# A change to a kernel

A Trainium2 kernel in Tile for eight cores. Each change is traced through the code before it is run; then its result is given, and at the end why.

## The inputs

From the reference program:

~~~python
D_MODEL = 1024
BATCH = 1
SEQ = 512
DEPTH = 2
DEC_BATCH = 1
DEC_SEQ = 256
PAST_LEN = 128
N_META = 16
BLOCK = 128
WINDOW = 128
N_HEADS = 8
N_KV_HEADS = 2
GQA_GROUP = N_HEADS // N_KV_HEADS
HEAD_DIM = 64
Q_DIM = N_HEADS * HEAD_DIM
KV_DIM = N_KV_HEADS * HEAD_DIM
POOL_DIM = D_MODEL // 2
POOL_WINDOWS = (2, 4, 8, 16)
N_POOL_GROUPS = len(POOL_WINDOWS)
POOL_GROUP = POOL_DIM // N_POOL_GROUPS
IN_DIM = Q_DIM + 2 * KV_DIM + POOL_DIM
MIX_DIM = Q_DIM + POOL_DIM
N_FOURIER_GROUPS = 4
FOURIER_GROUP = D_MODEL // N_FOURIER_GROUPS
D_FF = 2816
N_EVEN = (DEPTH + 1) // 2
N_ODD = DEPTH // 2
EPS = 1e-6
NEG_INF = -1e30
kernel_name = "hybrid_bidir_swa_pool_fnet_encoder"
_drawn_inputs = setup_float32
def setup_float32(seed: int = 0) -> dict:
    key = jax.random.key(0)
    ks = jax.random.split(key, 20)
    f32 = jnp.float32
    def nrm(k, shape, scale):
        return jax.random.normal(k, shape, f32) * scale
    def gain(k, shape):
        return 1.0 + 0.02 * jax.random.normal(k, shape, f32)
    return {
        "x_prompt": nrm(ks[0], (BATCH, SEQ, D_MODEL), 1.0),
        "x_sample": nrm(ks[1], (DEC_BATCH, DEC_SEQ, D_MODEL), 1.0),
        "meta_tokens": nrm(ks[2], (N_META, D_MODEL), 1.0),
        "norm_ffn1": gain(ks[3], (DEPTH, D_MODEL)),
        "ffn1_w_gate": nrm(ks[4], (DEPTH, D_MODEL, D_FF), D_MODEL ** -0.5),
        "ffn1_w_up": nrm(ks[5], (DEPTH, D_MODEL, D_FF), D_MODEL ** -0.5),
        "ffn1_w_down": nrm(ks[6], (DEPTH, D_FF, D_MODEL), D_FF ** -0.5),
        "norm_mix": gain(ks[7], (DEPTH, D_MODEL)),
        "w_in_ap": nrm(ks[8], (N_EVEN, D_MODEL, IN_DIM), D_MODEL ** -0.5),
        "attn_sink": nrm(ks[9], (N_EVEN, N_HEADS), 0.5),
        "pool_w": nrm(ks[10], (N_EVEN, N_POOL_GROUPS, POOL_GROUP, POOL_GROUP), POOL_GROUP ** -0.5),
        "pool_scale": gain(ks[11], (N_EVEN, POOL_DIM)),
        "w_out_ap": nrm(ks[12], (N_EVEN, MIX_DIM, D_MODEL), MIX_DIM ** -0.5),
        "w_out_fourier": nrm(ks[13], (N_ODD, D_MODEL, D_MODEL), D_MODEL ** -0.5),
        "norm_ffn2": gain(ks[14], (DEPTH, D_MODEL)),
        "ffn2_w_gate": nrm(ks[15], (DEPTH, D_MODEL, D_FF), D_MODEL ** -0.5),
        "ffn2_w_up": nrm(ks[16], (DEPTH, D_MODEL, D_FF), D_MODEL ** -0.5),
        "ffn2_w_down": nrm(ks[17], (DEPTH, D_FF, D_MODEL), D_FF ** -0.5),
        "norm_final": gain(ks[18], (D_MODEL,)),
    }
def setup_float32(seed=0):
    import zlib
    import numpy as np
    out = dict(_drawn_inputs(seed))
    spreads = {}
    factors = {'norm_ffn1': 5.222,
     'norm_mix': 3.657,
     'attn_sink': 60.352,
     'pool_scale': 5.024,
     'norm_ffn2': 6.078,
     'norm_final': 8.391}
    for name, (base, spread) in spreads.items():
        noise = np.random.default_rng([zlib.crc32(name.encode()), seed]).standard_normal(out[name].shape)
        drawn = base * np.exp(spread * noise) if base else spread * noise
        out[name] = __import__('jax').numpy.asarray(drawn.astype(out[name].dtype))
    for name, factor in factors.items():
        out[name] = (out[name] * factor).astype(out[name].dtype)
    return out
def setup_inputs():
    return {k: jnp.asarray(v).astype(jnp.bfloat16) for k, v in setup_float32(0).items()}
~~~

## The kernel

This version passes the check below. Lines that stand in the diff are not repeated here, as marked.

~~~python
import math
import ml_dtypes
import numpy as np
import concourse.bass as bass
import concourse.tile as tile
from concourse import mybir
BF = mybir.dt.bfloat16
F32 = mybir.dt.float32
I32 = mybir.dt.int32
AF = mybir.ActivationFunctionType
ALU = mybir.AluOpType
ALL = ("core_a", "core_b", "hbm")
GROUPS = [list(range(8))]
EPS = 1e-6
D = 1024
FF = 352
MT = [(0, 128), (128, 128), (256, 96)]
CH = [
    dict(name="P1", seq=0, pos=0, T=256, tiles=[(0, 128), (128, 128)]),
    dict(name="P2", seq=0, pos=256, T=272, tiles=[(0, 128), (128, 128), (256, 16)]),
    dict(name="S", seq=1, pos=0, T=272, tiles=[(0, 128), (128, 128), (256, 16)]),
]
SEQS = [528, 272]
SEQ_TILES = [[(128 * i, min(128, L - 128 * i)) for i in range((L + 127) // 128)] for L in SEQS]
def input_shard_spec():
    return {
        "ffn1_w_gate": (None, None, ALL),
        "ffn1_w_up": (None, None, ALL),
        "ffn1_w_down": (None, ALL, None),
        "ffn2_w_gate": (None, None, ALL),
        "ffn2_w_up": (None, None, ALL),
        "ffn2_w_down": (None, ALL, None),
        "norm_mix": (None, ALL),
        "norm_ffn2": (None, ALL),
        "norm_final": (ALL,),
        "attn_sink": (None, ALL),
        "pool_w": (None, ("core_a", "core_b"), "hbm", None),
        "pool_scale": (None, ("core_a", "core_b")),
        "w_out_fourier": (None, None, ALL),
    }
def _bf(a):
    return np.ascontiguousarray(np.asarray(a, dtype=np.float64).astype(np.float32).astype(ml_dtypes.bfloat16))
def _dft(n, rows, cols, scale, fn):
    k = (np.outer(rows, cols) % n).astype(np.float64)
    return fn(2 * np.pi * k / n) * scale
# ... lines 46 to 57 stand in the diff
    c["dftf"] = _bf(np.stack([cf, sf]).transpose(2, 0, 1, 3))
    for s, L in enumerate(SEQS):
        nt = len(SEQ_TILES[s])
        t = np.zeros((128, nt, 2, L))
        for i, (o, n) in enumerate(SEQ_TILES[s]):
            t[:n, i, 0] = _dft(L, np.arange(o, o + n), np.arange(L), L ** -0.5, np.cos)
            t[:n, i, 1] = -_dft(L, np.arange(o, o + n), np.arange(L), L ** -0.5, np.sin)
        c["dftl%d" % s] = _bf(t)
    nt = sum(len(x) for x in SEQ_TILES)
    pb = np.zeros((8, 128, nt, 144))
    for r in range(8):
        w = (2, 4, 8, 16)[r // 2]
        j = 0
        for s, L in enumerate(SEQS):
            B = np.zeros((L, L))
            for t in range(L):
                lo, hi = max(t - w // 2, 0), min(t + w - w // 2, L)
                B[lo:hi, t] = 1.0 / (hi - lo)
                B[t, t] -= 1.0
            for o, n in SEQ_TILES[s]:
                for q in range(144):
                    t = o - 8 + q
                    if 0 <= t < L:
                        pb[r, :n, j, q] = B[o : o + n, t]
                j += 1
    c["poolb"] = _bf(pb)
    return c
def kernel(tc, ins, outs):
    nc = tc.nc
    cst = {k: nc.inline_tensor(v, name="kc_" + k) for k, v in _consts().items()}
    pools = []
    def pool(name, bufs, psum=False):
        cm = tc.psum_pool(name=name, bufs=bufs) if psum else tc.sbuf_pool(name=name, bufs=bufs)
        pools.append(cm)
        return cm.__enter__()
    P = pool("persist", 1)
    X = pool("xload", 3)
    W = pool("work", 3)
    W2 = pool("work2", 2)
# ... lines 97 to 104 stand in the diff
        t = P.tile(shape, dt, name=name, tag=tag, bufs=3) if tag else P.tile(shape, dt, name=name)
        dma(t[:], src, eng)
        return t
    def x_rows(ch, off, n):
        src = ins["x_prompt"] if ch["seq"] == 0 else ins["x_sample"]
        a = ch["pos"] + off
        parts = []
        if a < 16:
            parts.append((0, 16 - a, ins["meta_tokens"][a:16, :]))
            parts.append((16 - a, n - (16 - a), src[0, 0 : a + n - 16, :]))
        else:
            parts.append((0, n, src[0, a - 16 : a - 16 + n, :]))
        return parts
    xt = {}
    def load_x(ci):
# ... lines 120 to 126 stand in the diff
        k = (f, l)
        if which == "g":
            wg[k] = load("wg%d%d" % k, [128, 8, FF], BF, ins["ffn%d_w_gate" % f][l].rearrange("(k p) f -> p k f", p=128), tag="wg")
        elif which == "u":
            wu[k] = load("wu%d%d" % k, [128, 8, FF], BF, ins["ffn%d_w_up" % f][l].rearrange("(k p) f -> p k f", p=128), tag="wu")
        else:
            t = P.tile([128, 3, D], BF, name="wd%d%d" % k, tag="wd", bufs=3)
            src = ins["ffn%d_w_down" % f][l]
# ... lines 135 to 162 stand in the diff
    nc.vector.memset(ones8[:], 1.0 / D)
    hb = [P.tile([128, 8, c["T"]], BF, name="hb" + c["name"]) for c in CH]
    own = [P.tile([128, c["T"]], BF, name="own" + c["name"]) for c in CH]
    row = [P.tile([1, c["T"]], BF, name="row" + c["name"]) for c in CH]
    rows = [P.tile([8, c["T"]], BF, name="rows" + c["name"]) for c in CH]
    send = [P.tile([128, 8, c["T"]], BF, name="send" + c["name"]) for c in CH]
    recv = [P.tile([128, 8, c["T"]], BF, name="recv" + c["name"]) for c in CH]
    h = [P.tile([128, c["T"]], F32, name="h" + c["name"]) for c in CH]
    rbc = [None] * 3
    rtok = [None] * 3
    def newton(v, out, n, tag):
        sh = W2.tile([128, n], I32, name="nsh", tag="nsh" + tag)
        nc.vector.tensor_single_scalar(sh[:], v[:].bitcast(I32), 1, op=ALU.logical_shift_right)
        y = W2.tile([128, n], F32, name="ny", tag="ny" + tag)
        nc.vector.tensor_scalar(y[:].bitcast(I32), sh[:], -1.0, float(0x5F3759DF), op0=ALU.mult, op1=ALU.add)
        for it in range(2):
            a = W2.tile([128, n], F32, name="na", tag="na" + tag)
            nc.vector.tensor_tensor(a[:], y[:], y[:], op=ALU.mult)
            b = W2.tile([128, n], F32, name="nb", tag="nb" + tag)
            nc.vector.scalar_tensor_tensor(b[:], in0=a[:], scalar=-0.5, in1=v[:], op0=ALU.mult, op1=ALU.mult)
            if it == 1:
                y2 = out
            else:
                y2 = W2.tile([128, n], F32, name="ny2", tag="ny2" + tag)
# ... lines 187 to 216 stand in the diff
            cc.wait_inc(cc.sems[0], inc, acquire=[recv[ci][:]])
    def exchange_ag(ci):
        with tc.collective(replica_groups=GROUPS, shared_outs=[hb[ci][:], rows[ci][:]], sems=2, stream="c%d" % ci) as cc:
            inc = cc.remote_dma_broadcast_einops(hb[ci][:], own[ci][:], remote_sem=cc.sems[0], repeat="R p f -> S p R f")
# ... lines 221 to 305 stand in the diff
    w_loc = P.tile([128, D], BF, name="w_loc")
    w_pg = P.tile([128, D], BF, name="w_pg")
# ... lines 308 to 314 stand in the diff
    poolb = P.tile([128, 8, 144], BF, name="poolb")
    sbufs = [P.tile([128, 385], F32, name="s_%d" % i) for i in range(3)]
    def load_mixer():
        wi = ins["w_in_ap"][0]
        offs = [pid_s * 64, (pid_s // 4) * 64 + 512, (pid_s // 4) * 64 + 640, pid_s * 64 + 768]
        for q in range(4):
            dma(w_in[:, :, 64 * q : 64 * q + 64], wi[:, bass.ds(offs[q], 64)].rearrange("(k p) f -> p k f", p=128))
        wo = ins["w_out_ap"][0]
        dma(w_loc[0:64, :], wo[bass.ds(pid_s * 64, 64), :])
# ... lines 324 to 342 stand in the diff
            nc.scalar.copy(w_loc[64:128, 512 * hf : 512 * hf + 512], pw[64:128, :])
    qT = [P.tile([64, L], BF, name="qT%d" % s) for s, L in enumerate(SEQS)]
# ... lines 345 to 414 stand in the diff
        for m in range(8):
            pd = PD.tile([128, 512], F32, name="pso", tag="pd")
            nc.tensor.matmul(pd[:, :T], w_loc[:, 128 * m : 128 * m + 128], mixT[s][:, pos : pos + T], start=True, stop=True)
            if m % 2:
                nc.vector.tensor_copy(send[ci][:, m, :], pd[:, :T])
            else:
                nc.scalar.copy(send[ci][:, m, :], pd[:, :T])
        exchange_rs(ci)
    wf = P.tile([128, 8, 128], BF, name="wf")
    dftf = P.tile([128, 2, 2, 256], BF, name="dftf")
    dftl = [P.tile([128, len(SEQ_TILES[s]), 2, L], BF, name="dftl%d" % s) for s, L in enumerate(SEQS)]
    wcs = P.tile([128, 8, 256], BF, name="wcs")
    ftok = [[P.tile([128, 256], BF, name="ft%d_%d" % (s, i)) for i in range(len(SEQ_TILES[s]))] for s in range(2)]
    def load_fourier():
        dma(wf[:], ins["w_out_fourier"][0].rearrange("(k p) f -> p k f", p=128))
        dma(dftf[:], cst["dftf"][:, :, :, :])
        for s in range(2):
            dma(dftl[s][:], cst["dftl%d" % s][:, :, :, :])
    def prep_fourier():
        wv = wf[:].rearrange("p (g k) f -> p g k f", k=2)
        ov = wcs[:].rearrange("p (g m) f -> p g m f", m=2)
        for cs in range(2):
            for m in range(2):
                pw = PD.tile([128, 4, 128], F32, name="pwf", tag="pd")
                for k in range(2):
                    nc.tensor.matmul(pw[:], dftf[:, cs, k, 128 * m : 128 * m + 128], wv[:, :, k, :], start=k == 0, stop=k == 1)
                nc.scalar.copy(ov[:, :, m, 128 * cs : 128 * cs + 128], pw[:])
# ... lines 442 to 453 stand in the diff
        pf = PD.tile([128, 512], F32, name="pf2", tag="pd")
        nt = len(SEQ_TILES[s])
        for i, (o, n) in enumerate(SEQ_TILES[s]):
            for cs in range(2):
                nc.tensor.matmul(pf[:, :T], ftok[s][i][:n, 128 * cs : 128 * cs + 128], dftl[s][:n, i, cs, pos : pos + T], start=i == 0 and cs == 0, stop=i == nt - 1 and cs == 1)
# ... lines 459 to 532 stand in the diff
~~~

## The check

Each version is built for the chip and then run in the instruction-level simulator with its race detector on. The run must end, and the outputs must be finite and agree with the reference within bounds. A version can fail by a data race, a semaphore race, a deadlock, NaN or inf, wrong values, a read of memory that it has not written, or a refusal by the build. The simulator fills memory that was never written with NaN and refuses most reads of bytes that still belong to an earlier tile. Tile gives a tile its slot at its first write; tiles of one tag take their slots in the order in which the code first writes them, while other ready work may be reordered; a deadlock over slots is found when the kernel is built. The race detector takes semaphore waits and drains, with what follows from them, as order. Queue order serves between TensorE's matmuls and transposes, except in the row-tile case below; on another engine it does not order a compute instruction's write after an earlier compute instruction's read, whatever the distance. It also counts as data races, when nothing orders them, two engines on one PSUM bank and 32-partition quadrant, reads included; two matmuls from different row tiles of one tiling mode into one bank and quadrant; and two Pool instructions in which different Q7 cores both read or both write the same 16 partitions, the cores being counted from each operand's start partition. A wait on an engine's compute instruction covers its earlier compute instructions. Most reads of SBUF or PSUM bytes last written under another tensor's name are refused, padding included.

## Change 1, to the kernel above

~~~diff
--- before.py
+++ after.py
@@ -46,12 +46,11 @@
 def _consts():
     c = {}
     c["ident"] = _bf(np.eye(128))
-    c["ident32"] = np.eye(128, dtype=np.float32)
     p = np.arange(128)[:, None]
     col = np.arange(384)[None, :]
     dist = np.abs(p + 128 - col)
     c["ndist"] = _bf(np.where(dist <= 128, -dist.astype(np.float64), -1e36))
-    c["slopes"] = np.ascontiguousarray(np.tile((2.0 ** -(np.arange(8) + 1.0))[None, :], (128, 1)).astype(np.float32))
+    c["slopes"] = np.ascontiguousarray(np.tile((2.0 ** -(np.arange(8) + 1.0))[:, None, None], (1, 128, 1)).astype(np.float32))
     fr = np.arange(256)
     cf = _dft(256, fr, fr, 1.0 / 16.0, np.cos).reshape(2, 128, 256)
     sf = _dft(256, fr, fr, 1.0 / 16.0, np.sin).reshape(2, 128, 256)
@@ -97,8 +96,6 @@
     PG = pool("pg", 2, True)
     PD = pool("pd", 3, True)
     PM = pool("pm", 1, True)
-    pid_s = nc.sync.partition_id()
-    pid_v = nc.vector.partition_id()
     def dma(out, in_, eng=None):
         return (eng or nc.sync).dma_start(out=out, in_=in_)
     def load(name, shape, dt, src, eng=None, tag=None):
@@ -120,7 +117,7 @@
         for ti, (o, n) in enumerate(CH[ci]["tiles"]):
             t = X.tile([128, D], BF, name="xt", tag="xt", bufs=5)
             for p0, pn, src in x_rows(CH[ci], o, n):
-                dma(t[p0 : p0 + pn, :], src, nc.scalar)
+                dma(t[p0 : p0 + pn, :], src)
             xt[ci, ti] = t
     wg, wu, wd = {}, {}, {}
     def load_w(f, l, which):
@@ -135,28 +132,27 @@
             dma(t[:, 0:2, :], src[0:256, :].rearrange("(k p) f -> p k f", p=128))
             dma(t[0:96, 2, :], src[256:352, :])
             wd[k] = t
-    def column(name, src1d):
-        a = P.tile([128, 1], BF, name=name + "b")
-        dma(a[:], src1d.rearrange("(p o) -> p o", o=1), nc.gpsimd)
-        b = P.tile([128, 1], F32, name=name)
-        nc.gpsimd.tensor_copy(b[:], a[:])
-        return b
+    ident = P.tile([128, 128], BF, name="ident")
+    grow = P.tile([16, 128], BF, name="grow")
+    gcol = P.tile([128, 16], F32, name="gcol")
+    grow1 = P.tile([1, 128], BF, name="grow1")
+    gcol1 = P.tile([128, 1], F32, name="gcol1")
+    G_MIX, G_F2, G_FIN, G_PS = [8, 9], [10, 11], 12, 13
     load_x(0)
-    g0bc = P.tile([128, D], BF, name="g0bc")
-    dma(g0bc[:], ins["norm_ffn1"][0:1, :].broadcast_to([128, D]))
-    ident = load("ident", [128, 128], BF, cst["ident"][:, :])
+    dma(ident[:], cst["ident"][:, :])
+    nc.gpsimd.memset(grow[:], 0.0)
+    nc.gpsimd.dma_start(out=grow[0:8, :], in_=ins["norm_ffn1"][0].rearrange("(k p) -> k p", p=128))
+    nc.gpsimd.dma_start(out=grow[8:10, :], in_=ins["norm_mix"][:, :])
+    nc.gpsimd.dma_start(out=grow[10:12, :], in_=ins["norm_ffn2"][:, :])
+    nc.gpsimd.dma_start(out=grow[12:13, :], in_=ins["norm_final"][:].rearrange("(o p) -> o p", o=1))
+    nc.gpsimd.dma_start(out=grow[13:14, :], in_=ins["pool_scale"][:, :])
     load_w(1, 0, "g")
     load_w(1, 0, "u")
+    load_w(1, 0, "d")
     load_x(1)
     load_x(2)
-    load_w(1, 0, "d")
-    ident32 = load("ident32", [128, 128], F32, cst["ident32"][:, :])
-    g_mix = [column("gmix%d" % l, ins["norm_mix"][l, :]) for l in range(2)]
-    g_f2 = [column("gf2%d" % l, ins["norm_ffn2"][l, :]) for l in range(2)]
-    pid_g = nc.gpsimd.partition_id()
-    g_f1 = column("gf11", ins["norm_ffn1"][1, bass.ds(pid_g * 128, 128)])
-    g_fin = column("gfin", ins["norm_final"][:])
-    pscale = column("pscale", ins["pool_scale"][0, :])
+    pid_s = nc.sync.partition_id()
+    pid_p = nc.tensor.partition_id()
     ones = P.tile([128, 1], BF, name="ones")
     nc.vector.memset(ones[:], 1.0)
     ones8 = P.tile([8, 1], BF, name="ones8")
@@ -187,30 +183,46 @@
             nc.vector.scalar_tensor_tensor(y2[:], in0=b[:], scalar=1.5, in1=y[:], op0=ALU.add, op1=ALU.mult)
             y = y2
         return out
-    def prologue(ci):
-        ch = CH[ci]
+    def prep_gains():
+        ps = PM.tile([128, 16], BF, name="psg0", tag="pm")
+        nc.tensor.transpose(ps[:], grow[:], ident[:16, :16])
+        nc.vector.tensor_copy(gcol[:], ps[:])
+    def pro_stats(ci):
+        ch = CH[ci]
+        nt = len(ch["tiles"])
+        v = W.tile([128, 3], F32, name="v", tag="v")
+        nc.vector.memset(v[:], 1.0)
+        ss = W.tile([128, 3], F32, name="ss0", tag="ss0")
         for ti, (o, n) in enumerate(ch["tiles"]):
             x = xt[ci, ti]
-            ss = W.tile([128, 1], F32, name="ss0", tag="ss0")
-            junk = W2.tile([128, D], BF, name="junk", tag="junk", bufs=1)
-            nc.scalar.activation(junk[:n, :], x[:n, :], AF.Square, accum_out=ss[:n, :])
-            v = W.tile([128, 1], F32, name="v0", tag="v0")
-            if n < 128:
-                nc.vector.memset(v[:], 1.0)
-            nc.vector.tensor_scalar(v[:n, :], ss[:n, :], 1.0 / D, EPS, op0=ALU.mult, op1=ALU.add)
-            r = W.tile([128, 1], F32, name="r0", tag="r0")
-            newton(v, r, 1, "p")
-            xn = W2.tile([128, D], BF, name="xn", tag="xn")
-            nc.vector.scalar_tensor_tensor(xn[:n, :], in0=x[:n, :], scalar=r[:n, :], in1=g0bc[:n, :], op0=ALU.mult, op1=ALU.mult)
+            junk = W2.tile([128, D], BF, name="junk", tag="junk")
+            if ci == 0 and ti == 1:
+                nc.vector.tensor_tensor_reduce(junk[:n, :], x[:n, :], x[:n, :], 1.0, 0.0, ALU.mult, ALU.add, ss[:n, ti : ti + 1])
+            else:
+                nc.scalar.activation(junk[:n, :], x[:n, :], AF.Square, accum_out=ss[:n, ti : ti + 1])
+        full = sum(1 for _, n in ch["tiles"] if n == 128)
+        nc.vector.tensor_scalar(v[:, :full], ss[:, :full], 1.0 / D, EPS, op0=ALU.mult, op1=ALU.add)
+        if full < nt:
+            n = ch["tiles"][-1][1]
+            nc.vector.tensor_scalar(v[:n, full:nt], ss[:n, full:nt], 1.0 / D, EPS, op0=ALU.mult, op1=ALU.add)
+        finish_stats(ci, v)
+    def pro_transpose(ci):
+        ch = CH[ci]
+        for ti, (o, n) in enumerate(ch["tiles"]):
+            x = xt[ci, ti]
             ps = PD.tile([128, 8, 128], BF, name="pst", tag="pd")
             for k in range(8):
-                nc.tensor.transpose(ps[:, k, :n], xn[:n, 128 * k : 128 * k + 128], ident[:n, :n])
-            (nc.scalar.copy if ti % 2 else nc.vector.tensor_copy)(hb[ci][:, :, o : o + n], ps[:, :, :n])
-            xs = W.tile([128, 128], BF, name="xs", tag="xs")
-            nc.vector.tensor_copy(xs[:n, :], x[:n, bass.ds(pid_v * 128, 128)])
-            ps2 = PM.tile([128, 128], BF, name="pst2", tag="pm")
-            nc.tensor.transpose(ps2[:, :n], xs[:n, :], ident[:n, :n])
-            nc.scalar.copy(h[ci][:, o : o + n], ps2[:, :n])
+                nc.tensor.transpose(ps[:, k, :n], x[:n, 128 * k : 128 * k + 128], ident[:n, :n])
+            ka = 5
+            nc.vector.tensor_tensor(hb[ci][:, 0:ka, o : o + n], ps[:, 0:ka, :n], gcol[:, 0:ka].unsqueeze(2).broadcast_to([128, ka, n]), op=ALU.mult)
+            for k in range(ka, 8):
+                nc.scalar.activation(hb[ci][:, k, o : o + n], ps[:, k, :n], AF.Copy, scale=gcol[:, k : k + 1])
+    def pro_resid(ci):
+        ch = CH[ci]
+        ps2 = PM.tile([128, 512], BF, name="pst2", tag="pm")
+        for ti, (o, n) in enumerate(ch["tiles"]):
+            nc.tensor.transpose(ps2[:, o : o + n], xt[ci, ti][:n, bass.ds(pid_p * 128, 128)], ident[:n, :n])
+        nc.scalar.copy(h[ci][:], ps2[:, : ch["T"]])
     def exchange_rs(ci):
         with tc.collective(replica_groups=GROUPS, shared_outs=[recv[ci][:]], sems=1, stream="c%d" % ci) as cc:
             inc = cc.remote_dma_broadcast_einops(recv[ci][:], send[ci][:], remote_sem=cc.sems[0], rearrange="R p S f -> S p R f")
@@ -221,85 +233,118 @@
             inc2 = cc.remote_dma_broadcast_einops(rows[ci][:], row[ci][:], remote_sem=cc.sems[1], repeat="R p f -> S (R p) f")
             cc.wait_inc(cc.sems[0], inc, acquire=[hb[ci][:]])
             cc.wait_inc(cc.sems[1], inc2, acquire=[rows[ci][:]])
-    def publish(ci, gain):
+    def publish1(ci, gain):
         T = CH[ci]["T"]
-        nc.vector.tensor_scalar(own[ci][:], h[ci][:], gain[:], None, op0=ALU.mult)
         sq = W.tile([128, 272], BF, name="sq", tag="sq")
         nc.scalar.activation(sq[:, :T], h[ci][:], AF.Square)
+        nc.vector.tensor_scalar(own[ci][:], h[ci][:], gain, None, op0=ALU.mult)
+        return sq
+    def publish2(ci, sq):
+        T = CH[ci]["T"]
         ps = PM.tile([1, 512], F32, name="pss", tag="pm")
         nc.tensor.matmul(ps[:, :T], ones[:], sq[:, :T], start=True, stop=True)
         nc.scalar.copy(row[ci][:], ps[:, :T])
         exchange_ag(ci)
-    def norm_in(ci, need_bc=True):
+    def finish_stats(ci, v):
+        r = W.tile([128, 3], F32, name="rt", tag="rt%d" % ci, bufs=2)
+        newton(v, r, 3, "n")
+        rh = W.tile([128, 3], BF, name="rh", tag="rh%d" % ci, bufs=2)
+        nc.vector.tensor_copy(rh[:], r[:])
+        rl = W.tile([128, 3], BF, name="rl", tag="rl%d" % ci, bufs=2)
+        nc.vector.tensor_tensor(rl[:], r[:], rh[:], op=ALU.subtract)
+        rtok[ci] = (r, rh, rl)
+    def norm_stats(ci):
         ch = CH[ci]
         nt = len(ch["tiles"])
+        v = W.tile([128, 3], F32, name="v", tag="v")
+        nc.vector.memset(v[:], 1.0)
         ps = PM.tile([128, 4], F32, name="psr", tag="pm")
         for i, (o, n) in enumerate(ch["tiles"]):
             nc.tensor.matmul(ps[:n, i : i + 1], rows[ci][:, o : o + n], ones8[:], start=True, stop=True)
-        v = W.tile([128, 3], F32, name="v", tag="v")
-        if any(n < 128 for _, n in ch["tiles"]):
-            nc.vector.memset(v[:, nt - 1 : nt], 1.0)
-            nc.vector.tensor_scalar(v[:, : nt - 1], ps[:, : nt - 1], EPS, None, op0=ALU.add)
+        full = sum(1 for _, n in ch["tiles"] if n == 128)
+        nc.vector.tensor_scalar(v[:, :full], ps[:, :full], EPS, None, op0=ALU.add)
+        if full < nt:
             n = ch["tiles"][-1][1]
-            nc.vector.tensor_scalar(v[:n, nt - 1 : nt], ps[:n, nt - 1 : nt], EPS, None, op0=ALU.add)
-        else:
-            nc.vector.tensor_scalar(v[:, :nt], ps[:, :nt], EPS, None, op0=ALU.add)
-            if nt < 3:
-                nc.vector.memset(v[:, nt:], 1.0)
-        r = W.tile([128, 3], F32, name="rt", tag="rt%d" % ci, bufs=2)
-        newton(v, r, 3, "n")
-        rtok[ci] = r
-        if need_bc:
-            pb = PM.tile([128, 512], F32, name="prb", tag="pm")
-            for i, (o, n) in enumerate(ch["tiles"]):
-                nc.tensor.matmul(pb[:, o : o + n], r[:n, i : i + 1].broadcast_to([n, 128]), ident32[:n, :n], start=True, stop=True)
-            b = W.tile([128, 272], F32, name="rb", tag="rb%d" % ci, bufs=1)
-            nc.scalar.copy(b[:, : ch["T"]], pb[:, : ch["T"]])
-            rbc[ci] = b
-    def ffn(ci, f, l, first=False):
+            nc.vector.tensor_scalar(v[:n, full:nt], ps[:n, full:nt], EPS, None, op0=ALU.add)
+        finish_stats(ci, v)
+    def norm_bc(ci):
+        ch = CH[ci]
+        _, rh, rl = rtok[ci]
+        pb = PM.tile([128, 512], F32, name="prb", tag="pm")
+        for i, (o, n) in enumerate(ch["tiles"]):
+            for j, t in enumerate((rh, rl)):
+                nc.tensor.matmul(pb[:, o : o + n], t[:n, i : i + 1].broadcast_to([n, 128]), ident[:n, :n], start=j == 0, stop=j == 1)
+        b = W.tile([128, 272], F32, name="rb", tag="rb%d" % ci, bufs=1)
+        nc.scalar.copy(b[:, : ch["T"]], pb[:, : ch["T"]])
+        rbc[ci] = b
+    def ffn(ci, f, l, first=False, hooks={}):
         T = CH[ci]["T"]
         key = (f, l)
-        if not first:
-            norm_in(ci)
         act = W2.tile([128, 3, 272], BF, name="act", tag="act")
-        for mi, (m0, mn) in enumerate(MT):
-            pg = PG.tile([128, 512], F32, name="psg", tag="g")
+        pgs, pus = {}, {}
+        def hook(n):
+            for fn in hooks.get(n, ()):
+                fn()
+        def gate(mi):
+            m0, mn = MT[mi]
+            pgs[mi] = pg = PG.tile([128, 512], F32, name="psg", tag="g")
             for k in range(8):
                 nc.tensor.matmul(pg[:mn, :T], wg[key][:, k, m0 : m0 + mn], hb[ci][:, k, :], start=k == 0, stop=k == 7)
-            pu = PG.tile([128, 512], F32, name="psu", tag="u")
+        def up(mi):
+            m0, mn = MT[mi]
+            pus[mi] = pu = PG.tile([128, 512], F32, name="psu", tag="u")
             for k in range(8):
                 nc.tensor.matmul(pu[:mn, :T], wu[key][:, k, m0 : m0 + mn], hb[ci][:, k, :], start=k == 0, stop=k == 7)
+        def elem(mi):
+            m0, mn = MT[mi]
             s = W.tile([128, 272], F32, name="sg", tag="sg")
-            if first:
-                nc.scalar.activation(s[:mn, :T], pg[:mn, :T], AF.Silu)
-            else:
-                t = W.tile([128, 272], F32, name="tg", tag="tg")
-                nc.vector.tensor_tensor(t[:mn, :T], pg[:mn, :T], rbc[ci][:mn, :T], op=ALU.mult)
-                nc.scalar.activation(s[:mn, :T], t[:mn, :T], AF.Silu)
-            nc.vector.tensor_tensor(act[:mn, mi, :T], pu[:mn, :T], s[:mn, :T], op=ALU.mult)
+            t = W.tile([128, 272], F32, name="tg", tag="tg")
+            nc.vector.tensor_tensor(t[:mn, :T], pgs[mi][:mn, :T], rbc[ci][:mn, :T], op=ALU.mult)
+            nc.scalar.activation(s[:mn, :T], t[:mn, :T], AF.Silu)
+            nc.vector.tensor_tensor(act[:mn, mi, :T], pus[mi][:mn, :T], s[:mn, :T], op=ALU.mult)
+        gate(0)
+        if first:
+            gate(1)
+            norm_bc(ci)
+            up(0)
+            elem(0)
+        else:
+            norm_stats(ci)
+            up(0)
+            gate(1)
+            norm_bc(ci)
+            elem(0)
+        hook("m0")
+        up(1)
+        elem(1)
+        hook("m1")
+        gate(2)
+        up(2)
+        elem(2)
+        hook("m2")
         for m in range(8):
             pd = PD.tile([128, 512], F32, name="psd", tag="pd")
             for ki, (k0, kn) in enumerate(MT):
                 nc.tensor.matmul(pd[:, :T], wd[key][:kn, ki, 128 * m : 128 * m + 128], act[:kn, ki, :T], start=ki == 0, stop=ki == 2)
-            if m % 2:
+            if m in (4, 6, 7):
                 nc.vector.tensor_copy(send[ci][:, m, :], pd[:, :T])
             else:
                 nc.scalar.copy(send[ci][:, m, :], pd[:, :T])
+            hook("d%d" % m)
         exchange_rs(ci)
+        hook("end")
     def reduce_add(ci, kind):
         T = CH[ci]["T"]
-        a = W2.tile([128, 4, 272], BF, name="ra", tag="ra")
+        a = W2.tile([128, 4, 272], BF, name="ra", tag="ra", bufs=1)
         nc.vector.tensor_tensor(a[:, :, :T], recv[ci][:, 0:4, :], recv[ci][:, 4:8, :], op=ALU.add)
-        b = W2.tile([128, 2, 272], F32, name="rb2", tag="rb2")
+        b = W2.tile([128, 2, 272], F32, name="rb2", tag="rb2", bufs=1)
         nc.vector.tensor_tensor(b[:, :, :T], a[:, 0:2, :T], a[:, 2:4, :T], op=ALU.add)
-        c = W2.tile([128, 272], F32, name="rc", tag="rc")
+        c = W2.tile([128, 272], F32, name="rc", tag="rc", bufs=1)
         nc.vector.tensor_tensor(c[:, :T], b[:, 0, :T], b[:, 1, :T], op=ALU.add)
         if kind == "ffn":
-            d = W2.tile([128, 272], F32, name="rd", tag="rd")
+            d = W2.tile([128, 272], F32, name="rd", tag="rd", bufs=1)
             nc.vector.scalar_tensor_tensor(d[:, :T], in0=c[:, :T], scalar=0.5, in1=rbc[ci][:, :T], op0=ALU.mult, op1=ALU.mult)
             nc.vector.tensor_tensor(h[ci][:], h[ci][:], d[:, :T], op=ALU.add)
-        elif kind == "ffn0":
-            nc.vector.scalar_tensor_tensor(h[ci][:], in0=c[:, :T], scalar=0.5, in1=h[ci][:], op0=ALU.mult, op1=ALU.add)
         else:
             nc.vector.tensor_tensor(h[ci][:], h[ci][:], c[:, :T], op=ALU.add)
     w_in = P.tile([128, 8, 256], BF, name="w_in")
@@ -308,7 +353,6 @@
     wpl = P.tile([64, 128], BF, name="wpl")
     negd = P.tile([128, 384], BF, name="negd")
     bias = P.tile([128, 384], F32, name="abias")
-    slp = P.tile([128, 8], F32, name="slp")
     slp1 = P.tile([128, 1], F32, name="slp1")
     sinkb = P.tile([128, 1], BF, name="sinkb")
     sink = P.tile([128, 1], F32, name="sink")
@@ -324,19 +368,22 @@
         dma(w_pg[:], wo[bass.ds((pid_s // 2) * 128 + 512, 128), :])
         dma(wpl[:], ins["pool_w"][0, 0])
         dma(negd[:], cst["ndist"][:, :])
-        dma(slp[:], cst["slopes"][:, :])
+        dma(slp1[:], cst["slopes"][bass.ds(pid_s, 1), :, :].rearrange("o p q -> (o p) q"))
+        dma(grow1[:], ins["norm_ffn1"][1:2, bass.ds(pid_s * 128, 128)])
         dma(sinkb[:], ins["attn_sink"][0:1, 0:1].broadcast_to([128, 1]))
         dma(poolb[:], cst["poolb"][bass.ds(pid_s, 1), :, :, :].rearrange("o p t q -> (o p) t q"))
     def prep_mixer():
-        nc.vector.tensor_copy(slp1[:], slp[:, bass.ds(pid_v, 1)])
-        nc.gpsimd.tensor_scalar(bias[:], negd[:], slp1[:], None, op0=ALU.mult)
+        pg1 = PM.tile([128, 2], BF, name="pg1", tag="pm")
+        nc.tensor.transpose(pg1[:, 0:1], grow1[:], ident[:1, :1])
+        nc.vector.tensor_copy(gcol1[:], pg1[:, 0:1])
+        nc.vector.tensor_scalar(bias[:], negd[:], slp1[:], None, op0=ALU.mult)
         nc.vector.tensor_copy(sink[:], sinkb[:])
         for s in sbufs:
             nc.vector.tensor_copy(s[:, 384:385], sinkb[:])
         pt = PM.tile([128, 128], BF, name="wplT", tag="pm")
         nc.tensor.transpose(pt[:, :64], wpl[:], ident[:64, :64])
         wplT = P.tile([128, 64], BF, name="wplT")
-        nc.scalar.activation(wplT[:], pt[:, :64], AF.Copy, scale=pscale[:])
+        nc.scalar.activation(wplT[:], pt[:, :64], AF.Copy, scale=gcol[:, G_PS : G_PS + 1])
         for hf in range(2):
             pw = PD.tile([128, 512], F32, name="pwc", tag="pd")
             nc.tensor.matmul(pw[64:128, :], wplT[:], w_pg[:, 512 * hf : 512 * hf + 512], start=True, stop=True)
@@ -345,70 +392,99 @@
     kT = [P.tile([64, L], BF, name="kT%d" % s) for s, L in enumerate(SEQS)]
     vu = [[P.tile([128, 128], BF, name="vu%d_%d" % (s, i)) for i in range(len(SEQ_TILES[s]))] for s in range(2)]
     mixT = [P.tile([128, L], BF, name="mixT%d" % s) for s, L in enumerate(SEQS)]
-    def in_proj(ci):
+    def in_proj(ci, hooks={}):
         ch = CH[ci]
         T, s, pos = ch["T"], ch["seq"], ch["pos"]
-        norm_in(ci)
+        def vproj(i):
+            o, n = ch["tiles"][i]
+            pv = PG.tile([128, 512], F32, name="pvu", tag="u")
+            for k in range(8):
+                nc.tensor.matmul(pv[:n, :128], hb[ci][:, k, o : o + n], w_in[:, k, 128:256], start=k == 0, stop=k == 7)
+            nc.scalar.activation(vu[s][(pos + o) // 128][:n, :], pv[:n, :128], AF.Copy, scale=rtok[ci][0][:n, i : i + 1])
         pq = PG.tile([128, 512], F32, name="pqk", tag="g")
         for k in range(8):
             nc.tensor.matmul(pq[:, :T], w_in[:, k, 0:128], hb[ci][:, k, :], start=k == 0, stop=k == 7)
+        norm_stats(ci)
+        vproj(0)
+        vproj(1)
+        norm_bc(ci)
         nc.vector.scalar_tensor_tensor(qT[s][:, pos : pos + T], in0=pq[0:64, :T], scalar=0.125, in1=rbc[ci][0:64, :T], op0=ALU.mult, op1=ALU.mult)
         nc.vector.tensor_tensor(kT[s][:, pos : pos + T], pq[64:128, :T], rbc[ci][64:128, :T], op=ALU.mult)
-        for i, (o, n) in enumerate(ch["tiles"]):
-            pv = PG.tile([128, 512], F32, name="pvu", tag="u")
-            for k in range(8):
-                nc.tensor.matmul(pv[:n, :128], hb[ci][:, k, o : o + n], w_in[:, k, 128:256], start=k == 0, stop=k == 7)
-            nc.scalar.activation(vu[s][(pos + o) // 128][:n, :], pv[:n, :128], AF.Copy, scale=rtok[ci][:n, i : i + 1])
+        if len(ch["tiles"]) > 2:
+            vproj(2)
+    class Attn:
+        def __init__(self, s, i):
+            self.s, self.i = s, i
+            L = SEQS[s]
+            self.q0, self.qn = SEQ_TILES[s][i]
+            self.k0, self.k1 = max(0, self.q0 - 128), min(L, self.q0 + 256)
+            self.kn = self.k1 - self.k0
+            self.lo = 384 - self.kn
+            self.kts = [j for j in range(len(SEQ_TILES[s])) if self.k0 <= SEQ_TILES[s][j][0] < self.k1]
+        def score(self, sb):
+            s, qn, lo = self.s, self.qn, self.lo
+            c0 = self.k0 - (self.q0 - 128)
+            ps = PG.tile([128, 512], F32, name="pqk2", tag="g")
+            nc.tensor.matmul(ps[:qn, : self.kn], qT[s][:, self.q0 : self.q0 + qn], kT[s][:, self.k0 : self.k1], start=True, stop=True)
+            m = W.tile([128, 1], F32, name="am", tag="am")
+            nc.vector.tensor_tensor_reduce(sb[:qn, lo:384], ps[:qn, : self.kn], bias[:qn, c0 : c0 + self.kn], 1.0, sink[:qn, :], ALU.add, ALU.max, m[:qn, :])
+            nm = W.tile([128, 1], F32, name="anm", tag="anm")
+            nc.vector.tensor_scalar(nm[:qn, :], m[:qn, :], -1.0, None, op0=ALU.mult)
+            self.pe = W.tile([128, 385], BF, name="ape", tag="ape")
+            self.den = W.tile([128, 1], F32, name="aden", tag="aden")
+            nc.scalar.activation(self.pe[:qn, lo:385], sb[:qn, lo:385], AF.Exp, bias=nm[:qn, :], accum_out=self.den[:qn, :])
+        def normalize(self):
+            qn, lo = self.qn, self.lo
+            rec = W.tile([128, 1], F32, name="arec", tag="arec")
+            nc.vector.reciprocal(rec[:qn, :], self.den[:qn, :])
+            self.pn = W.tile([128, 384], BF, name="apn", tag="apn")
+            nc.vector.tensor_scalar(self.pn[:qn, lo:384], self.pe[:qn, lo:384], rec[:qn, :], None, op0=ALU.mult)
+        def flip(self):
+            s, qn = self.s, self.qn
+            pt = PD.tile([128, 3, 128], BF, name="apt", tag="pd")
+            self.pT = W.tile([128, 3, 128], BF, name="apT", tag="apT")
+            for a, j in enumerate(self.kts):
+                ko, kk = SEQ_TILES[s][j]
+                c = self.lo + ko - self.k0
+                nc.tensor.transpose(pt[:kk, a, :qn], self.pn[:qn, c : c + kk], ident[:qn, :qn])
+            nf = sum(1 for j in self.kts if SEQ_TILES[s][j][1] == 128)
+            if nf:
+                nc.scalar.copy(self.pT[:, :nf, :qn], pt[:, :nf, :qn])
+            if nf < len(self.kts):
+                kk = SEQ_TILES[s][self.kts[-1]][1]
+                nc.vector.tensor_copy(self.pT[:kk, nf, :qn], pt[:kk, nf, :qn])
+        def mix(self):
+            s, i, qn, q0 = self.s, self.i, self.qn, self.q0
+            po = PG.tile([128, 512], F32, name="apo", tag="u")
+            base = 0 if s == 0 else len(SEQ_TILES[0])
+            srcs = [(i, 8, 0, qn)]
+            if i > 0:
+                srcs.append((i - 1, 136, 0, min(8, qn)))
+            if i + 1 < len(SEQ_TILES[s]):
+                srcs.append((i + 1, 0, qn - 8, 8))
+            for a, (j, b0, o0, w) in enumerate(srcs):
+                kk = SEQ_TILES[s][j][1]
+                nc.tensor.matmul(po[64:128, o0 : o0 + w], vu[s][j][:kk, 64:128], poolb[:kk, base + j, b0 : b0 + w], start=a == 0, stop=a == len(srcs) - 1)
+            for a, j in enumerate(self.kts):
+                kk = SEQ_TILES[s][j][1]
+                nc.tensor.matmul(po[0:64, :qn], vu[s][j][:kk, 0:64], self.pT[:kk, a, :qn], start=a == 0, stop=a == len(self.kts) - 1)
+            nc.vector.tensor_copy(mixT[s][:, q0 : q0 + qn], po[:, :qn])
     cnt = [0]
-    def attn_tile(s, i):
-        L = SEQS[s]
-        q0, qn = SEQ_TILES[s][i]
-        k0, k1 = max(0, q0 - 128), min(L, q0 + 256)
-        c0 = k0 - (q0 - 128)
-        kn = k1 - k0
-        sb = sbufs[cnt[0] % 3]
-        cnt[0] += 1
-        ps = PG.tile([128, 512], F32, name="pqk2", tag="g")
-        nc.tensor.matmul(ps[:qn, :kn], qT[s][:, q0 : q0 + qn], kT[s][:, k0:k1], start=True, stop=True)
-        lo = 384 - kn
-        m = W.tile([128, 1], F32, name="am", tag="am")
-        nc.vector.tensor_tensor_reduce(sb[:qn, lo:384], ps[:qn, :kn], bias[:qn, c0 : c0 + kn], 1.0, sink[:qn, :], ALU.add, ALU.max, m[:qn, :])
-        nm = W.tile([128, 1], F32, name="anm", tag="anm")
-        nc.vector.tensor_scalar(nm[:qn, :], m[:qn, :], -1.0, None, op0=ALU.mult)
-        pe = W.tile([128, 385], BF, name="ape", tag="ape")
-        den = W.tile([128, 1], F32, name="aden", tag="aden")
-        nc.scalar.activation(pe[:qn, lo:385], sb[:qn, lo:385], AF.Exp, bias=nm[:qn, :], accum_out=den[:qn, :])
-        rec = W.tile([128, 1], F32, name="arec", tag="arec")
-        nc.vector.reciprocal(rec[:qn, :], den[:qn, :])
-        pn = W.tile([128, 384], BF, name="apn", tag="apn")
-        nc.vector.tensor_scalar(pn[:qn, lo:384], pe[:qn, lo:384], rec[:qn, :], None, op0=ALU.mult)
-        kts = [j for j in range(len(SEQ_TILES[s])) if k0 <= SEQ_TILES[s][j][0] < k1]
-        pt = PD.tile([128, 3, 128], BF, name="apt", tag="pd")
-        pT = W.tile([128, 3, 128], BF, name="apT", tag="apT")
-        for a, j in enumerate(kts):
-            ko, kk = SEQ_TILES[s][j]
-            nc.tensor.transpose(pt[:kk, a, :qn], pn[:qn, lo + ko - k0 : lo + ko - k0 + kk], ident[:qn, :qn])
-        full = [a for a, j in enumerate(kts) if SEQ_TILES[s][j][1] == 128]
-        nf = len(full)
-        if nf:
-            nc.scalar.copy(pT[:, :nf, :qn], pt[:, :nf, :qn])
-        if nf < len(kts):
-            kk = SEQ_TILES[s][kts[-1]][1]
-            nc.vector.tensor_copy(pT[:kk, nf, :qn], pt[:kk, nf, :qn])
-        po = PG.tile([128, 512], F32, name="apo", tag="u")
-        for a, j in enumerate(kts):
-            kk = SEQ_TILES[s][j][1]
-            nc.tensor.matmul(po[0:64, :qn], vu[s][j][:kk, 0:64], pT[:kk, a, :qn], start=a == 0, stop=a == len(kts) - 1)
-        base = 0 if s == 0 else len(SEQ_TILES[0])
-        srcs = [(i, 8, 0, qn)]
-        if i > 0:
-            srcs.append((i - 1, 136, 0, min(8, qn)))
-        if i + 1 < len(SEQ_TILES[s]):
-            srcs.append((i + 1, 0, qn - 8, 8))
-        for a, (j, b0, o0, w) in enumerate(srcs):
-            kk = SEQ_TILES[s][j][1]
-            nc.tensor.matmul(po[64:128, o0 : o0 + w], vu[s][j][:kk, 64:128], poolb[:kk, base + j, b0 : b0 + w], start=a == 0, stop=a == len(srcs) - 1)
-        nc.vector.tensor_copy(mixT[s][:, q0 : q0 + qn], po[:, :qn])
+    def attention(jobs, after={}):
+        ts = [Attn(s, i) for s, i in jobs]
+        n = len(ts)
+        for t in range(n + 2):
+            if t < n:
+                ts[t].score(sbufs[cnt[0] % 3])
+                cnt[0] += 1
+            if 0 <= t - 1 < n:
+                ts[t - 1].normalize()
+            if 0 <= t - 2 < n:
+                ts[t - 2].mix()
+                for fn in after.get(t - 2, ()):
+                    fn()
+            if 0 <= t - 1 < n:
+                ts[t - 1].flip()
     def out_proj(ci):
         ch = CH[ci]
         T, s, pos = ch["T"], ch["seq"], ch["pos"]
@@ -442,12 +518,12 @@
     def fourier1(ci):
         ch = CH[ci]
         s, pos = ch["seq"], ch["pos"]
-        norm_in(ci, need_bc=False)
+        norm_stats(ci)
         for i, (o, n) in enumerate(ch["tiles"]):
             pf = PG.tile([128, 512], F32, name="pf1", tag="g" if i % 2 else "u")
             for k in range(8):
                 nc.tensor.matmul(pf[:n, :256], hb[ci][:, k, o : o + n], wcs[:, k, :], start=k == 0, stop=k == 7)
-            nc.scalar.activation(ftok[s][(pos + o) // 128][:n, :], pf[:n, :256], AF.Copy, scale=rtok[ci][:n, i : i + 1])
+            nc.scalar.activation(ftok[s][(pos + o) // 128][:n, :], pf[:n, :256], AF.Copy, scale=rtok[ci][0][:n, i : i + 1])
     def fourier2(ci):
         ch = CH[ci]
         T, s, pos = ch["T"], ch["seq"], ch["pos"]
@@ -459,74 +535,96 @@
         nc.vector.tensor_tensor(h[ci][:], h[ci][:], pf[:, :T], op=ALU.add)
     def final(ci):
         ch = CH[ci]
-        norm_in(ci, need_bc=False)
+        norm_stats(ci)
         for i, (o, n) in enumerate(ch["tiles"]):
             ps = PD.tile([128, 8, 128], BF, name="psf", tag="pd")
             for k in range(8):
                 nc.tensor.transpose(ps[:n, k, :], hb[ci][:, k, o : o + n], ident[:])
             ot = W2.tile([128, 8, 128], BF, name="ot", tag="ot")
-            nc.vector.tensor_scalar(ot[:n, 0:4], ps[:n, 0:4], rtok[ci][:n, i : i + 1], None, op0=ALU.mult)
-            nc.scalar.activation(ot[:n, 4:8], ps[:n, 4:8], AF.Copy, scale=rtok[ci][:n, i : i + 1])
+            nc.vector.tensor_scalar(ot[:n, 0:4], ps[:n, 0:4], rtok[ci][0][:n, i : i + 1], None, op0=ALU.mult)
+            nc.scalar.activation(ot[:n, 4:8], ps[:n, 4:8], AF.Copy, scale=rtok[ci][0][:n, i : i + 1])
             a = ch["pos"] + o
             skip = max(0, 16 - a)
             a0 = a + skip - 16
             dst = outs[ch["seq"]][0, a0 : a0 + n - skip, :]
             dma(dst, ot[skip:n].rearrange("p k f -> p (k f)"))
-    C3 = range(3)
-    for c in C3:
-        prologue(c)
-        ffn(c, 1, 0, first=True)
-        if c == 0:
-            load_mixer()
-            load_w(2, 0, "g")
-            load_w(2, 0, "u")
-            load_w(2, 0, "d")
-    prep_mixer()
-    for c in C3:
-        reduce_add(c, "ffn0")
-        publish(c, g_mix[0])
-        if c == 0:
-            load_w(1, 1, "g")
-            load_w(1, 1, "u")
-            load_w(1, 1, "d")
-            load_fourier()
-            load_w(2, 1, "g")
-            load_w(2, 1, "u")
-            load_w(2, 1, "d")
-    for c in C3:
-        in_proj(c)
-    for i in range(len(SEQ_TILES[0])):
-        attn_tile(0, i)
-    out_proj(0)
-    out_proj(1)
-    for i in range(len(SEQ_TILES[1])):
-        attn_tile(1, i)
-    out_proj(2)
-    prep_fourier()
-    for c in C3:
-        reduce_add(c, "mix")
-        publish(c, g_f2[0])
-    for c in C3:
-        ffn(c, 2, 0)
-    for c in C3:
-        reduce_add(c, "ffn")
-        publish(c, g_f1)
-    for c in C3:
-        ffn(c, 1, 1)
-    for c in C3:
-        reduce_add(c, "ffn")
-        publish(c, g_mix[1])
-    for c in C3:
-        fourier1(c)
-    for c in C3:
-        fourier2(c)
-        publish(c, g_f2[1])
-    for c in C3:
-        ffn(c, 2, 1)
-    for c in C3:
-        reduce_add(c, "ffn")
-        publish(c, g_fin)
-    for c in C3:
-        final(c)
+    def pub_hooks(ci, kind, gain):
+        st = {}
+        def a():
+            reduce_add(ci, kind)
+            st["sq"] = publish1(ci, gain)
+        def b():
+            publish2(ci, st["sq"])
+        return a, b
+    def col(i):
+        return gcol[:, i : i + 1]
+    def run():
+        prep_gains()
+        pro_stats(0)
+        pro_transpose(0)
+        ffn(0, 1, 0, first=True, hooks={"m1": [lambda: pro_stats(1), lambda: pro_transpose(1)], "d7": [lambda: pro_resid(0)]})
+        load_mixer()
+        for q in "gud":
+            load_w(2, 0, q)
+        a, b = pub_hooks(0, "ffn", col(G_MIX[0]))
+        ffn(1, 1, 0, first=True, hooks={"m1": [lambda: pro_stats(2), lambda: pro_transpose(2)], "m2": [a], "d5": [b], "d7": [lambda: pro_resid(1)]})
+        for q in "gud":
+            load_w(1, 1, q)
+        load_fourier()
+        for q in "gud":
+            load_w(2, 1, q)
+        a, b = pub_hooks(1, "ffn", col(G_MIX[0]))
+        ffn(2, 1, 0, first=True, hooks={"m0": [prep_mixer], "m2": [a], "d5": [b], "d7": [lambda: pro_resid(2)]})
+        in_proj(0)
+        in_proj(1)
+        a, b = pub_hooks(2, "ffn", col(G_MIX[0]))
+        attention([(0, 0), (0, 1), (0, 2), (0, 3), (0, 4)], {1: [lambda: out_proj(0), a, b], 4: [lambda: out_proj(1)]})
+        prep_fourier()
+        in_proj(2)
+        a, b = pub_hooks(0, "mix", col(G_F2[0]))
+        attention([(1, 0), (1, 1), (1, 2)], {0: [a, b], 2: [lambda: out_proj(2)]})
+        a, b = pub_hooks(1, "mix", col(G_F2[0]))
+        a()
+        b()
+        a, b = pub_hooks(2, "mix", col(G_F2[0]))
+        ffn(0, 2, 0, hooks={"m2": [a], "d5": [b]})
+        a, b = pub_hooks(0, "ffn", gcol1[:])
+        ffn(1, 2, 0, hooks={"m2": [a], "d5": [b]})
+        a, b = pub_hooks(1, "ffn", gcol1[:])
+        ffn(2, 2, 0, hooks={"m2": [a], "d5": [b]})
+        a, b = pub_hooks(2, "ffn", gcol1[:])
+        ffn(0, 1, 1, hooks={"m2": [a], "d5": [b]})
+        a, b = pub_hooks(0, "ffn", col(G_MIX[1]))
+        ffn(1, 1, 1, hooks={"m2": [a], "d5": [b]})
+        a, b = pub_hooks(1, "ffn", col(G_MIX[1]))
+        ffn(2, 1, 1, hooks={"m2": [a], "d5": [b]})
+        fourier1(0)
+        fourier1(1)
+        sq = []
+        for c in range(2):
+            fourier2(c)
+            sq.append(publish1(c, col(G_F2[1])))
+        for c in range(2):
+            publish2(c, sq[c])
+        a, b = pub_hooks(2, "ffn", col(G_MIX[1]))
+        a()
+        b()
+        fourier1(2)
+        fourier2(2)
+        s2 = publish1(2, col(G_F2[1]))
+        publish2(2, s2)
+        ffn(0, 2, 1)
+        a, b = pub_hooks(0, "ffn", col(G_FIN))
+        ffn(1, 2, 1, hooks={"m2": [a], "d5": [b]})
+        a, b = pub_hooks(1, "ffn", col(G_FIN))
+        ffn(2, 2, 1, hooks={"m1": [lambda: final(0)], "m2": [a], "d5": [b]})
+        a, b = pub_hooks(2, "ffn", col(G_FIN))
+        final(1)
+        a()
+        b()
+        final(2)
+    ET = mybir.EngineType
+    with tc.manual_schedule(engines={ET.PE, ET.Activation, ET.DVE}):
+        run()
     for cm in reversed(pools):
         cm.__exit__(None, None, None)
~~~

### Trace

1. The diff in order.
   - `_consts`: drops `ident32`; `slopes` becomes [8,128,1].
   - `pid_s` moves down, `pid_v` goes and `pid_p` comes on the tensor engine.
   - `load_x`: DMA moves from scalar to sync; tag "xt" keeps `bufs=5`.
   - Gain columns become `grow` [16,128], `gcol` [128,16], `grow1`, `gcol1`; `load_w(1,0,"d")` moves ahead of `load_x(1)`.
   - `prologue` splits into `prep_gains`, `pro_stats`, `pro_transpose`, `pro_resid` (tags "pm", "pd", "v", "ss0", "junk").
   - `publish` and `norm_in` split; `norm_bc` uses the bf16 pair `rh`, `rl`.
   - `ffn` takes hooks; the `reduce_add` temporaries get `bufs=1`.
   - Mixer: `slp` goes, `slp1` is loaded directly, `grow1` is transposed into `pg1`.
   - `in_proj`, `Attn` and `attention` are pipelined; `fourier1` and `final` use `rtok[ci][0]`.
   - `run()` is placed under `tc.manual_schedule(engines={ET.PE, ET.Activation, ET.DVE})`.

2. Constants and gains. Is every row of `grow` written? The memset covers all 16 rows. The DMAs then write 0..7 (8×128 from 1024), 8..9, 10..11, 12 and 13. The sharded norms have 128 columns, as the old columns of 128 partitions imply. Rows 14 and 15 stay 0. The transpose gives [128,16] bf16 in PSUM; 16 is even, so the paired slots of the Trainium skill's PSUM page land properly. `G_MIX`, `G_F2`, `G_FIN` and `G_PS` index the matching rows, so this closes.

3. `slp1` takes `cst["slopes"][bass.ds(pid_s, 1), :, :]`, one [1,128,1] slab holding 2^-(core+1), so the value equals the old one. `grow1` holds row 1 of `norm_ffn1` at this core's 128 columns. `pg1[:, 0:1]` has one element per partition: by the PSUM page its partner slot is zeroed, and that is column 1 of the two-column tile, which nothing reads.

4. Moved statistics. `norm_ffn1[0]` now multiplies after the transpose per feature, and the per-token factor goes through `rbc` to gate and up. The residual of the first FFN then needs the factor once more on the up branch: `act` holds unscaled up, and `reduce_add(ci, "ffn")` multiplies `c` by `rbc`. Values agree. For chunks with a 16-row third tile, `v` is memset to 1.0, then `v[:, :2]` and `v[:16, 2:3]` are overwritten; `ss` rows outside are not read. For P1, `full` is 2 and column 2 stays 1.0.

5. `norm_bc`: `rh` then `rl` accumulate with `start=j == 0, stop=j == 1` into column range o..o+n. Each tile's start clears bits over the whole bank's written quadrants, but the previous tile's two matmuls are finished by then, and data are kept. This closes.

6. Weight slots. Tag "wg" has 3 slots and keys in order (1,0), (2,0), (1,1), (2,1). `load_w(2,1)` is written before `ffn(2,1,0)`, the last reader of (1,0). Does anything in `ffn(2,1,0)` wait for sync work behind that DMA? Mixer and Fourier loads come earlier on sync; the next sync DMAs are outputs in `final`. The slot is freed by PE work that does not need it, so no cycle.

7. The "xt" slots. Tiles by chunk: P1 has 2, P2 has 3, S has 3, in all 8, with first writes ordered (0,0), (0,1), (1,0), (1,1), (1,2), (2,0), (2,1), (2,2). Five slots hold the first five. Readers of `xt[0,*]`: `pro_stats(0)`, `pro_transpose(0)`, `pro_resid(0)`. The last sits at hook "d7" of the first `ffn`. It needs only `xt[0,*]`, `ident` and the "pm" slot, so slots of (0,0) and (0,1) come free there, and (2,0) and (2,1) get loaded.

8. Does the first `ffn` reach "d7" while (2,0) waits for a slot? Its gate, up and down weights are all issued before `load_x(1)`, and gains come through gpsimd. Its "m1" hook reads `xt[1,*]`, which has slots 3 to 5. It reaches "d7".

9. Who frees the slot for (2,2)? After (2,0) and (2,1) the five slots hold (1,0), (1,1), (1,2), (2,0), (2,1). The readers of `xt[1,0]` end with `nc.tensor.transpose(ps2[:, o : o + n], xt[ci, ti][:n, bass.ds(pid_p * 128, 128)], ...)` in `pro_resid(1)`, hooked at "d7" of `ffn(1, 1, 0, ...)`. But the same call hooks `pro_stats(2), pro_transpose(2)` at "m1". Both read `xt[2,2]`.

10. Run that call on the PE queue: gate(0), gate(1), `norm_bc`, up(0), up(1), then `pro_transpose(2)` with ti = 0, 1, 2, eight transposes each. At ti = 2 the transposes wait for the DMA of (2,2). That DMA waits for a slot, and the earliest release among the five holders is `pro_resid(1)`. This lies behind gate(2), up(2) and 24 down matmuls on the same PE queue. The other holders are freed later still, by `pro_resid(2)` in the next `ffn`.

11. Could PE take `pro_resid(1)` first? The call order is fixed for PE, Activation and DVE by `tc.manual_schedule`, as its name and engine set show. Activation stands still too: `pro_stats(2)` squares `x[:16]` of (2,2) before the later `act` work. Before the change, the prologue of each chunk finished with its tiles before the next chunk's prologue, so five slots sufficed. Here six tiles of chunks 1 and 2 must live at once. The cycle holds on every run of that order.

12. Remaining places. `mix` now issues the pool half (partitions 64..127) before the attention half (0..63), different quadrants, and `vu` and `pT` precede them. The `ra`, `rb2`, `rc` and `rd` single buffers serialise only on DVE. `in_proj(2)` follows `b` of chunk 2. `fourier2` for chunks 0 and 1 follows both `fourier1` calls.

13. Weighing: values and indices close; the one certain fault is the slot cycle on "xt", six live tiles against `bufs=5`. The forecast is a deadlock found over slots at build, with the residual doubt in how strictly the manual schedule keeps PE order.

Verdict before the run: it deadlocks (chance of passing: 6 in 100).

### Result

The version deadlocked.

~~~text
concourse.bass_interp.DeadlockException: Deadlock detected!
Tile xt_150 (needed by I-151, InstDMACopy from kernel.py::100) is waiting for a slot of tag 'xt' (without tag= or offset=, a tile's tag is its name) of pool 'xload' (bufs=5); all of that tag's slots are held by xt_139, xt_141, xt_143, xt_145, xt_148.
Tile wg21_726 (needed by I-727, InstDMACopy from kernel.py::100) is waiting for a slot of tag 'wg' of pool 'persist' (bufs=3); all of that tag's slots are held by wg10_132, wg11_715, wg20_488.
Tile wu21_728 (needed by I-729, InstDMACopy from kernel.py::100) is waiting for a slot of tag 'wu' of pool 'persist' (bufs=3); all of that tag's slots are held by wu10_134, wu11_717, wu20_490.
Tile wd21_730 (needed by I-731, InstDMACopy from kernel.py::100) is waiting for a slot of tag 'wd' of pool 'persist' (bufs=3); all of that tag's slots are held by wd10_136, wd11_719, wd20_492.
If the tiles on a line above must be live at the same time, raise bufs= for their tag or give some of them another tag.
Core 0, ins I-559, InstActivation from kernel.py::202 deadlocked waiting for instruction I-151, InstDMACopy from kernel.py::100 to complete in instruction I-559
Core 0, ins I-561, InstTensorScalarPtr from kernel.py::207 deadlocked waiting for instruction I-559, InstActivation from kernel.py::202 to complete in instruction I-561
Core 0, ins I-564, InstTensorScalarPtr from kernel.py::171 deadlocked waiting for instruction I-561, InstTensorScalarPtr from kernel.py::207 to complete in instruction I-564
Core 0, ins I-566, InstTensorScalarPtr from kernel.py::173 deadlocked waiting for instruction I-564, InstTensorScalarPtr from kernel.py::171 to complete in instruction I-566
Core 0, ins I-568, InstTensorTensor from kernel.py::176 deadlocked waiting for instruction I-566, InstTensorScalarPtr from kernel.py::173 to complete in instruction I-568
[cut]
~~~

## Trying a fix

Step 9 found this fault. By allocation order, likely xt_150 with I-151 is tile (2,2), and xt_139, xt_141, xt_143, xt_145, xt_148 are (1,0) to (2,1). Chunks 1 and 2 need six slots together, one more than `bufs=5`.

~~~diff
--- before.py
+++ after.py
@@ -116,5 +116,5 @@
     def load_x(ci):
         for ti, (o, n) in enumerate(CH[ci]["tiles"]):
-            t = X.tile([128, D], BF, name="xt", tag="xt", bufs=5)
+            t = X.tile([128, D], BF, name="xt", tag="xt", bufs=6)
             for p0, pn, src in x_rows(CH[ci], o, n):
                 dma(t[p0 : p0 + pn, :], src)
~~~

With six slots, (2,1) and (2,2) reuse those of (0,0) and (0,1), which `pro_resid(0)` frees before `pro_stats(2)`. The sixth slot costs 2048 bytes per partition; dropping `xn`, `g0bc` and the second reduction buffers gives back more. The wg, wu and wd waits should end with `ffn(2, 1, 0)`. The remaining risk is a race or numerical fault in the new pipeline that the deadlock hid. Chance of passing: 77 in 100.

The patched version passed the check.

The run confirms that six slots end the deadlock and that the waits of the wg, wu and wd tags go with it; the patched version was not run on a chip. The patch cures the fault: the last reader of each slot that chunk 2 takes over, in `pro_resid(0)`, is written before the first read of chunk 2's tiles, in `pro_stats(2)`. It gives up 2048 bytes per partition and no part of the change. Placing `pro_resid(1)` ahead of `pro_stats(2)` is another place to mend.

## Why change 1 failed

The deciding rule is that a tile keeps its slot until its last reader is done, and the message lists the five holders. `manual_schedule` keeps PE, Activation and DVE in written order; that is inferred from its name and engine set, and the deadlock and the passing patch agree with it. Before the change, every read of a chunk's tiles was written in its own `prologue(c)`, ahead of the reads of the next chunk's tiles, so no reader that had to free a slot stood behind a read of a tile that waited for one, and five slots were enough.

On a chip. The build stops while the instructions are being ordered, so no program exists and nothing reaches a chip.

The trace in hindsight. The forecast was right and the cause is the real one. Steps 9 and 10 decided it and hold. Step 6's finding that the weight slots make "no cycle" agrees with the results: those lines in the message are downstream of the xt stall, and the patched version passes with the weight tags unchanged. Step 11 inferred strict order from the name `manual_schedule` and its engine set; the deadlock agrees with that. The trace named no second fault, and the run of the patched version showed none.

To carry over. When a prologue is split and hooked into a fixed instruction order, count for each rotating tag the tiles live between first write and last reader, and check that no reader which must free a slot waits, through its data or through the fixed order, for a read of the tile that needs that slot.
